# A change to a kernel

A Trainium2 kernel in raw Bass. Each change is traced through the code before it is run; then its result is given, and at the end why.

## The inputs

From the reference program:

~~~python
D_MODEL = 1024
BATCH = 1
SEQ = 256
DEPTH = 1
CHUNK = 64
D_MIX = D_MODEL
ATTN_HEADS = 8
ATTN_KV_HEADS = 2
HEAD_DIM = 64
ATTN_GROUP = ATTN_HEADS // ATTN_KV_HEADS
WINDOW = 128
WIN_CHUNKS = WINDOW // CHUNK
BAND = (WIN_CHUNKS + 1) * CHUNK
D_ATTN = ATTN_HEADS * HEAD_DIM
D_KV = ATTN_KV_HEADS * HEAD_DIM
POOL_WINDOWS = (2, 4, 8, 16)
POOL_GROUPS = len(POOL_WINDOWS)
D_POOL = D_MIX - D_ATTN
POOL_GROUP_DIM = D_POOL // POOL_GROUPS
D_IN = D_ATTN + 2 * D_KV + D_POOL
REL_BUCKETS = 32
REL_MAX_DIST = 128
PEER_KEYS = 128
PEER_EXPERTS = PEER_KEYS * PEER_KEYS
PEER_HEADS = 8
PEER_TOPK = 16
PEER_QDIM = 256
PEER_HALF = PEER_QDIM // 2
PEER_TOKEN_BLOCK = 128
EPS = 1e-6
NEG_INF = -1e30
N_HEADS = 8
HEAD_DIM_2 = D_MODEL // N_HEADS
ATTN_WIDTH = N_HEADS * HEAD_DIM_2
ROT_DIM = HEAD_DIM_2 // 4
ROPE_THETA = 500000.0
MOBA_BLOCK = 256
MOBA_TOPK = 3
Q_CHUNK = 32
LRU_WIDTH = D_MODEL
LRU_BLOCKS = 4
LRU_BLOCK_WIDTH = LRU_WIDTH // LRU_BLOCKS
CONV_WIDTH = 4
LRU_C = 8.0
def setup_inputs(seed=0):
    out = dict(first_inputs(seed))
    for name, value in second_inputs(seed + 1).items():
        if name != "x":
            out[name + "_2"] = value
    return out
def setup_inputs(seed=0):
    import zlib
    import numpy as np
    out = dict(_drawn_inputs(seed))
    spreads = {}
    factors = {'norm1_g': 3.441,
     'q_norm_g': 8.0,
     'k_norm_g': 8.0,
     'attn_sinks': 8.0,
     'pool_scale': 11.863,
     'norm2_g': 56.696,
     'b_rg_a_2': 64.0,
     'b_rg_i_2': 64.0,
     'rel_bias': 3.382,
     'attn_pre_norm_2': 6.232,
     'attn_post_norm_2': 32.027,
     'conv_b_2': 43.223,
     'mlp_pre_norm_2': 28.8,
     'mlp_post_norm_2': 33.855}
    for name, (base, spread) in spreads.items():
        noise = np.random.default_rng([zlib.crc32(name.encode()), seed]).standard_normal(out[name].shape)
        drawn = base * np.exp(spread * noise) if base else spread * noise
        out[name] = jnp.asarray(drawn.astype(out[name].dtype))
    for name, factor in factors.items():
        out[name] = (out[name] * factor).astype(out[name].dtype)
    return out
~~~

## The kernel

This version passes the check below. Parts that the changes do not touch are left out, as marked.

~~~python
import math
from contextlib import ExitStack
import numpy as np
import concourse.bass as bass
from concourse import mybir
F32 = mybir.dt.float32
F32R = mybir.dt.float32r
U32 = mybir.dt.uint32
ALU = mybir.AluOpType
ACT = mybir.ActivationFunctionType
AX = mybir.AxisListType.X
P = 128
SEQ = 256
NT = SEQ // P
D = 1024
NC_ = D // P
# ... lines 17 to 19 left out
HEADS = 8
# ... lines 21 to 28 left out
PH = 8
TOPK = 16
NKEYS = 128
SLOTS = NT * TOPK
TOPK_STAGES = 17
ROT = 32
HD2 = 128
RING = 4
SPLIT = 4
AHEAD = 3
# ... lines 39 to 47 stand in the diff
    a = ap.unsqueeze(axis)
    shape = list(a.shape)
    shape[axis] = n
    return a.broadcast_to(shape)
def build(nc, A, out):
    ctx = ExitStack()
    with ctx:
        def sb(name, shape, dt=F32):
            return ctx.enter_context(nc.sbuf_tensor(name, shape, dt))
        def sem(name):
            return ctx.enter_context(nc.semaphore(name))
        ps = ctx.enter_context(nc.psum_tensor("ps", [P, 8, 512], F32))
        def banks(b, n=1):
            return ps[:, b:b + n, :].rearrange("p b n -> p (b n)")
        ring = sb("ring", [P, RING, 1024])
        x = sb("x", [P, NT, D])
        xn = sb("xn", [P, NT, D])
        w_hl = sb("w_hl", [P, SPLIT, 2, 1024], F32R)
        xT = sb("xT", [P, 2, NC_, SEQ], F32R)
        with nc.sbuf_tensor("arena", [P, 16384], F32) as arena:
            pass
        sb("arena_lower", [P, 12288])
        yT = sb("yT", [P, 2, NC_, SEQ], F32R)
        arena2 = sb("arena2", [P, 6144])
        bias = sb("bias", [P, HEADS, SEQ])
        causal = sb("causal", [P, SEQ])
# ... lines 74 to 83 stand in the diff
        ssq = sb("ssq", [P, NT])
        root_spare = sb("root_spare", [P, 1])
        eps_col = sb("eps_col", [P, 1])
        root = sb("root", [P, NT])
        rinv = sb("rinv", [P, NT])
# ... lines 89 to 100 left out
        def view(buf, at, *dims):
            n = math.prod(dims)
            names = " ".join(f"d{i}" for i in range(len(dims)))
            return buf[:, at:at + n].rearrange(
                f"p ({names}) -> p {names}", **{f"d{i}": v for i, v in enumerate(dims)})
# ... lines 106 to 120 left out
        projT = view(arena, 0, 48, SEQ)
# ... lines 122 to 124 left out
        subk = view(arena2, 4096, 2 * PH, NKEYS)
        xc = view(arena2, 0, 8, SEQ)
        Rg = view(arena2, 2048, 8, SEQ)
# ... lines 128 to 135 stand in the diff
            if b == 0:
                return arena[:, 2560 + 512 * g:3072 + 512 * g]
            if g < 4:
                return arena[:, 2048 + 512 * g:2560 + 512 * g]
# ... lines 140 to 166 left out
        cols_ld, srow_ld, row_ld, cst_ld = map(sem, ("cols_ld", "srow_ld", "row_ld", "cst_ld"))
        rel_st, bias_ld, out_st = map(sem, ("rel_st", "bias_ld", "out_st"))
        w_ready = [sem(f"w_ready{i}") for i in range(RING)]
        w_used, w_hi, w_lo, rgw_ld = map(sem, ("w_used", "w_hi", "w_lo", "rgw_ld"))
        const_ready = sem("const_ready")
        spare_set = sem("spare_set")
        sq_done, root_done, inv_done = map(sem, ("sq_done", "root_done", "inv_done"))
# ... lines 174 to 177 left out
        rg_done, proj_evac, gated_evac = map(sem, ("rg_done", "proj_evac", "gated_evac"))
# ... lines 179 to 181 left out
        s_done, s_evac, mx_step, negm_done, exp_done, den_step, p_done = map(
            sem, ("s_done", "s_evac", "mx_step", "negm_done", "exp_done", "den_step", "p_done"))
        pT_done, pT_evac, pv_done, o_evac, oT_done, aT_done, aT_lo = map(
            sem, ("pT_done", "pT_evac", "pv_done", "o_evac", "oT_done", "aT_done", "aT_lo"))
        mix_added = sem("mix_added")
        spx, spa = sem("spx"), sem("spa")
        sc_done, sc_evac = sem("sc_done"), sem("sc_evac")
        tk = sem("tk")
        ex_done, gates_done = sem("ex_done"), sem("gates_done")
        uv_ready = [sem(f"uv_ready{i}") for i in range(GRING)]
        dots_done, gel_done, w_done, diag_made, v_used = map(
# ... lines 193 to 202 stand in the diff
            eng.sem_inc(passed[eng.engine], 1)
        passed = {nc.gpsimd.engine: sem("passed_pool"), nc.vector.engine: sem("passed_dve")}
        block = ctx.enter_context(nc.Block())
        @block.sync
        def _(sp_):
# ... lines 208 to 212 left out
            with sp_.Fori(0, groups) as j:
                for s in range(RING):
                    sp_.wait_ge(w_lo, j * RING + (s + 1))
                    sp_.dma_start(ring[:, s, :], A["weights"][RING * (j + 1) + s]).then_inc(w_ready[s], 16)
            for n in range(RING * (groups + 1), W_END):
                sp_.wait_ge(w_lo, n - RING + 1)
                sp_.dma_start(ring[:, n % RING, :], A["weights"][n]).then_inc(w_ready[n % RING], 16)
# ... lines 220 to 233 stand in the diff
                               pattern=[[-1, SEQ]], channel_multiplier=1).then_inc(const_ready, 1)
            def split_lo(n, i=None):
                if i is None:
                    pool.wait_ge(w_hi, n + 1)
                else:
                    hold(pool, w_hi, i * 8 + (n + 1))
                pool.tensor_tensor(w_hl[:, n % SPLIT, 1, :], ring[:, n % RING, :],
                                   w_hl[:, n % SPLIT, 0, :].bitcast(F32), ALU.subtract).then_inc(w_lo, 1)
# ... lines 242 to 253 left out
            for h in range(PH):
                pool.wait_ge(tk, (h + 1) * TOPK_STAGES)
# ... lines 256 to 272 stand in the diff
            act.dma_start(pool_w[:], A["pool_w"]).then_inc(srow_ld, 16)
            act.dma_start(subk[:], A["subkeys"]).then_inc(srow_ld, 16)
            def square_sum(t, src):
                act.activation(xn[:, t, :], src, ACT.Square, accum_out=ssq[:, t:t + 1]).then_inc(sq_done, 1)
            def load_root_table():
                act.activation(root_spare[:], root_spare[:], ACT.Sqrt)
            def square_root(r, t):
                act.wait_ge(sq_done, 2 * r + t + 1 if r else 2)
                act.activation(root[:, t:t + 1], ssq[:, t:t + 1], ACT.Sqrt, bias=eps_col[:],
                               scale=1.0 / D).then_inc(root_done, 1)
            def split_hi(n, i=None, step=8):
                def at(value, scale):
                    return value if i is None else i * scale + value
                act.wait_ge(w_ready[n % RING], at(16 * (n // RING + 1), step // RING * 16))
                if n >= SPLIT:
                    act.wait_ge(w_used, at(n - SPLIT + 1, step))
                act.activation(w_hl[:, n % SPLIT, 0, :], ring[:, n % RING, :], ACT.Identity).then_inc(w_hi, 1)
            def evac_xT(k, t, gain, chunks=range(NC_)):
                for c in chunks:
                    if c % 4 == 0:
                        act.wait_ge(tr_done, 4 * k + 2 * t + c // 4 + 1)
                    i = act.activation(xT[:, 0, c, t * P:(t + 1) * P],
                                       banks(2 * t, 2)[:, c * P:(c + 1) * P], ACT.Identity,
                                       scale=1.0 if gain is None else cols[:, gain + c:gain + c + 1])
                    if c % 4 == 3:
# ... lines 298 to 307 stand in the diff
            square_sum(0, x[:, 0, :])
            for t in range(NT):
                square_root(0, t)
# ... lines 311 to 358 left out
            def evac_probT(b):
                for g in range(6):
                    act.wait_ge(pT_done, 6 * b + g + 1)
                    act.copy(prob_group(b, g), banks(4 * b + g % 2)).then_inc(pT_evac, 1)
# ... lines 363 to 408 left out
            def pair_weights(h, p):
# ... lines 410 to 413 left out
                for m in (n, n + 1):
                    if m >= GRING:
                        act.wait_ge(v_used, m - GRING + 1)
                    act.activation(diag[:, m % GRING, :], ident[:], ACT.Identity,
                                   scale=wts[:, m:m + 1]).then_inc(diag_made, 1)
# ... lines 419 to 421 left out
            for h in range(PH):
                for p in range(SLOTS // 2):
# ... lines 424 to 480 stand in the diff
                               ACT.Identity).then_inc(aT_done, 1)
            gate_evacs(8)
# ... lines 483 to 499 stand in the diff
                for m in range(16):
                    if not isinstance(i, int):
                        split_hi(W_MLP + m + AHEAD, i, 16)
                    elif W_MLP + 16 * i + m + AHEAD < W_END:
                        split_hi(W_MLP + 16 * i + m + AHEAD)
                    if m < 8:
                        act.wait_ge(w_used, i * 16 + (W_MLP + m + 1))
                        act.activation(hid[:, m, :], banks((F_UP + m) % 2)[:, 0:SEQ], ACT.Relu).then_inc(proj_evac, 1)
# ... lines 508 to 518 stand in the diff
            act.wait_ge(out_st, 16 * NT)
        @block.vector
        def _(dve):
            def rstd(r, t):
                dve.wait_ge(root_done, 2 * r + t + 1)
                dve.reciprocal(rinv[:, t:t + 1], root[:, t:t + 1]).then_inc(inv_done, 1)
                dve.wait_ge(inv_done, 2 * r + t + 1)
            def normalised(t, with_gain=False):
                if with_gain:
                    dve.scalar_tensor_tensor(out=xn[:, t, :], in0=x[:, t, :], scalar=rinv[:, t:t + 1],
                                             in1=row_gain[:], op0=ALU.mult, op1=ALU.mult).then_inc(xn_done, 1)
                else:
                    dve.tensor_scalar(xn[:, t, :], x[:, t, :], rinv[:, t:t + 1], None,
                                      ALU.mult).then_inc(xn_done, 1)
            def split_lo(pair, c, src):
                return dve.tensor_tensor(pair[:, 1, c, :], src, pair[:, 0, c, :].bitcast(F32), ALU.subtract)
            def evac_xT(k, t, gain, chunks=range(NC_)):
# ... lines 536 to 599 left out
            for t in range(NT):
                dve.wait_ge(qk_scaled, 3 * (t + 1))
                q8 = qn[:, t, 0:4, :].rearrange("p j (k d) -> p (j k) d", d=HD)
                dve.tensor_tensor(q8, q8, bc(small_rows[:, 0:HD], 1, 8), ALU.mult).then_inc(qn_done, 1)
# ... lines 604 to 610 stand in the diff
                dve.wait_ge(pool_step, n + 1)
                dve.tensor_tensor(dst[:, n + 1:, lo:end], src[:, n + 1:, lo:end], src[:, n + 1:, lo - w:end - w],
                                  ALU.add).then_inc(pool_step, 1)
# ... lines 614 to 620 left out
                                  ALU.subtract).then_inc(pdiff_done, 1)
# ... lines 622 to 634 stand in the diff
                    n = 0
# ... lines 636 to 644 left out
                for t in range(NT):
                    dve.wait_ge(exp_done, 2 * b + t + 1)
                    if b == 0:
                        dve.tensor_tensor(den[:, t, :], den[:, t, :], esink[:, t, :], ALU.add).then_inc(den_step, 1)
                        dve.wait_ge(den_step, 2 * t + 1)
                    dve.reciprocal(rden[:, t, :], den[:, t, :]).then_inc(den_step, 1)
# ... lines 651 to 657 stand in the diff
                                  cols[:, C_PS + g:C_PS + g + 1], None, ALU.mult).then_inc(pool_evac, 1)
# ... lines 659 to 763 left out
            def add_experts(t):
                dve.wait_ge(v_used, PH * SLOTS - (NT - 1 - t) * TOPK)
                dve.tensor_tensor(x[:, t, :], x[:, t, :], banks(2 + 2 * t, 2), ALU.add).then_inc(x2_done, 1)
            topk(0)
            make_gates(0)
            for h in range(PH):
# ... lines 770 to 809 stand in the diff
            dve.tensor_tensor(a_sq, a_buf, a_buf, ALU.mult).then_inc(lru_step, 1)
# ... lines 811 to 819 left out
            for c in range(8):
# ... lines 821 to 827 stand in the diff
                c = slice(2 * n, 2 * n + 2)
                split_lo(yT, c, banks(b).rearrange("p (a b) -> p a b", a=2)).then_inc(aT_lo, 1)
            dve.wait_ge(hl_done, 1)
            dve.wait_ge(w_used, W_GATES + 16)
# ... lines 832 to 838 left out
            for m in range(8):
# ... lines 840 to 843 left out
                dve.tensor_tensor(projT[:, 32 + m, :], projT[:, 32 + m, :], projT[:, 40 + m, :],
                                  ALU.add).then_inc(merged_done, 1)
                dve.wait_ge(merged_done, 3 * m + 1)
# ... lines 847 to 862 stand in the diff
                evac_xT(3, t, C_MP)
            with dve.Fori(0, 4) as i:
                for m in range(8):
                    dve.wait_ge(proj_evac, i * 8 + (F_BA + m + 1))
                    dve.tensor_tensor(hid[:, m, :], hid[:, m, :], hid[:, m, :], ALU.mult).then_inc(hid_sq, 1)
                    dve.wait_ge(hid_sq, i * 16 + (2 * m + 1))
                    dve.tensor_copy(yT[:, 0, m, :], hid[:, m, :]).then_inc(hid_sq, 1)
# ... lines 870 to 876 stand in the diff
                pe.wait_ge(xn_done, 2 * k + t + 1)
                for c in range(NC_):
                    i = pe.transpose(banks(2 * t, 2)[:, c * P:(c + 1) * P],
                                     xn[:, t, c * P:(c + 1) * P], ident[:])
                    if c % 4 == 3:
                        i.then_inc(tr_done, 1)
            def weight(n, turn=None):
                pe.wait_ge(w_lo, n + 1 if turn is None else turn * 8 + (n + 1))
                return w_hl[:, n % SPLIT]
            def matmul3(dst, lhs, rhs, start, stop):
                pe.matmul(dst, lhs[0], rhs[0], start=start, stop=False)
                pe.matmul(dst, lhs[0], rhs[1], start=False, stop=False)
                return pe.matmul(dst, lhs[1], rhs[0], start=False, stop=stop)
            def parts(pair, *where):
                return [pair[(slice(None), k) + where] for k in range(2)]
            def product(f, n, rhs, wait, turn=None):
                w = weight(n, turn)
                wait()
                for c in range(NC_):
                    i = matmul3(banks(f % 2)[:, 0:SEQ], parts(w, slice(c * P, (c + 1) * P)), rhs(c),
                                c == 0, c == NC_ - 1)
                i.then_inc(w_used, 1)
            xTc = lambda c: parts(xT, c, slice(None))
            def fresh_xTc(k):
                def chunk(c):
                    if c % 2 == 0:
                        pe.wait_ge(xT_dve, 4 * k + 2 + c // 4 + 1)
                    return xTc(c)
                return chunk
            yTc = lambda c: parts(yT, c, slice(None))
            evacuated = lambda f, turn=None: (lambda: pe.wait_ge(
                proj_evac, f - 1 if turn is None else turn * 8 + (f - 1)))
            def row_product(n, lhs, first, last):
                w = weight(n)
                for t in range(NT):
                    for half in range(2):
# ... lines 913 to 920 stand in the diff
            pe.wait_ge(rel_cp, 1)
            for n in range(4):
                w = weight(W_Q + n)
# ... lines 924 to 1003 left out
            with pe.Fori(0, 2) as i:
# ... lines 1005 to 1016 left out
                for m in range(8):
                    product(F_PQ + m, W_PQ + m, fresh_xTc(1) if m == 0 else xTc, evacuated(F_PQ + m, i), i)
# ... lines 1019 to 1032 stand in the diff
                    pe.wait_ge(diag_made, n + 1)
                    for half in range(2):
                        j = pe.matmul(banks(2 + 2 * t + half), diag[:, n % GRING, :],
# ... lines 1036 to 1069 stand in the diff
                    f = F_RG + 8 * kind + m
                    g, jc = m // 2, m % 2
                    w = rg_w[:, 2 * kind + g // 2, :]
                    pe.wait_ge(proj_evac, f - 1)
                    for ic in range(2):
                        at = (g % 2 * 4 + ic * 2 + jc) * P
# ... lines 1076 to 1086 stand in the diff
            for n, b in enumerate((2, 3, 6, 7)):
                for h in (2 * n, 2 * n + 1):
# ... lines 1089 to 1098 left out
            for m in range(8):
                product(F_BA + m, W_BA + m, yTc,
                        evacuated(F_BA + m) if m < 2 else (lambda: pe.wait_ge(gated_evac, m - 1)))
# ... lines 1102 to 1110 stand in the diff
            for i in range(4):
                for m in range(8):
# ... lines 1113 to 1127 stand in the diff
    large = 8 + (np.log(np.maximum(n, 1).astype(np.float32) / np.float32(8)) / np.float32(math.log(16))
                 * np.float32(8)).astype(np.int32)
    return np.where(rel > 0, 16, 0) + np.where(n < 8, n, np.minimum(large, 15))
def feature_tiles(w):
    k, n = w.shape
    return w.reshape(k // P, P, n // P, P).transpose(2, 1, 0, 3).reshape(n // P, P, k)
def kernel(**inputs):
# ... lines 1135 to 1138 left out
    w2 = g["w_in_2"][0]
# ... lines 1140 to 1144 left out
    stream = [
        w_in[:, 0:512].reshape(4, 2, P, 512).transpose(0, 2, 1, 3).reshape(4, P, 1024),
        w_in[:, 512:768].reshape(2, 4, P, 256).transpose(0, 2, 1, 3).reshape(2, P, 1024),
# ... lines 1148 to 1155 stand in the diff
        feature_tiles(g["w_branch_lru_2"][0]),
        g["w_out_2"][0].reshape(8, P, D),
# ... lines 1158 to 1161 left out
    cols = [column("norm1_g"), column("pool_scale"), column("attn_pre_norm_2"), column("conv_w_2"),
            column("conv_b_2"), column("b_rg_a_2"), column("b_rg_i_2"), column("lru_lambda_2"),
            column("mlp_pre_norm_2")]
# ... lines 1165 to 1174 stand in the diff
        "x": g["x"][0].reshape(NT, P, D).transpose(1, 0, 2),
        "weights": np.concatenate(stream),
# ... lines 1177 to 1183 left out
        "pool_w": g["pool_w"][0].transpose(1, 0, 2),
# ... lines 1185 to 1193 stand in the diff
    nc = _bacc.Bacc("TRN2", target_bir_lowering=False, num_devices=1)
# ... lines 1195 to 1203 left out
~~~

## The check

Each version is built for the chip and then run in the instruction-level simulator with its race detector on. The run must end, and the outputs must be finite and agree with the reference within bounds. A version can fail by a data race, a semaphore race, a deadlock, NaN or inf, wrong values, a read of memory that it has not written, or a refusal by the build. The simulator fills memory that was never written with NaN and refuses most reads of bytes that still belong to an earlier tile.

## Change 1, to the kernel above

~~~diff
--- before.py
+++ after.py
@@ -39,9 +39,9 @@
 SPLIT_FIRST = 27
 GRING = 8
 W_Q, W_KV, W_P, W_OUT, W_PQ = 0, 4, 6, 10, 18
-W_QK2, W_XG2, W_V2, W_GATES = 34, 50, 66, 74
+W_X2, W_QK2, W_G2, W_V2, W_GATES = 34, 42, 58, 66, 74
 W_BA, W_BL, W_OUT2, W_MLP, W_END = 90, 98, 106, 114, 178
-F_P, F_PQ, F_QK2, F_XG2, F_RG, F_GATES = 0, 4, 20, 36, 52, 68
+F_P, F_PQ, F_X2, F_QK2, F_RG, F_G2, F_GATES = 0, 4, 20, 28, 44, 60, 68
 F_BA, F_BL, F_UP = 84, 92, 100
 C_N1, C_PS, C_AP, C_CW, C_CB, C_BA, C_BI, C_LAM, C_MP, C_END = 0, 8, 12, 20, 52, 60, 68, 76, 84, 92
 def bc(ap, axis, n):
@@ -74,10 +74,8 @@
         prob = sb("prob", [P, 3072])
         row_gain = sb("row_gain", [P, D])
         ident = sb("ident", [P, P])
-        zeros = sb("zeros", [P, 512])
         cols = sb("cols", [P, C_END])
         small_rows = sb("small_rows", [P, 2 * HD + HEADS])
-        swap = sb("swap", [ROT, ROT])
         onehot = sb("onehot", [32, REL_N])
         rel_sb = sb("rel_sb", [32, HEADS])
         iota16 = sb("iota16", [P, TOPK])
@@ -128,8 +126,8 @@
         Ig = view(arena2, 4096, 8, SEQ)
         rope_cos = bias[0:ROT, 0, :]
         rope_sin = bias[0:ROT, 1, :]
-        rope_tmp = prob[0:ROT, 0:2048].rearrange("p (h s) -> p h s", h=8)
-        a_buf = projT[:, 0:8, :]
+        swapped = [projT[0:ROT, 16:24, :], prob[0:ROT, 0:2048].rearrange("p (h s) -> p h s", h=8)]
+        a_buf = view(arena, 12288, 8, SEQ)
         a_sq = projT[:, 16:24, :]
         hid = projT[:, 0:8, :]
         def prob_group(b, g):
@@ -193,10 +191,11 @@
             sem, ("dots_done", "gel_done", "w_done", "diag_made", "v_used"))
         x2_done = sem("x2_done")
         v2_act, v2_dve = sem("v2_act"), sem("v2_dve")
-        swp_done, rope_step, rope_done = map(sem, ("swp_done", "rope_step", "rope_done"))
+        swap_ld = [sem(f"swap_ld{n}") for n in range(2)]
+        rope_step, rope_done, g_evac = map(sem, ("rope_step", "rope_done", "g_evac"))
         conv_step, a_done, th_done, lru_step, sqrt_done, hl_done, hid_sq = map(
             sem, ("conv_step", "a_done", "th_done", "lru_step", "sqrt_done", "hl_done", "hid_sq"))
-        gt_step, merged_done = sem("gt_step"), sem("merged_done")
+        gt_step, merged_done, sums_done = sem("gt_step"), sem("merged_done"), sem("sums_done")
         post_step, hid_done = map(sem, ("post_step", "hid_done"))
         def hold(eng, s, value):
             eng.wait_ge(s, value)
@@ -220,14 +219,13 @@
         @block.gpsimd
         def _(pool):
             pool.memset(ident[:], 0.0).then_inc(const_ready, 1)
-            pool.memset(zeros[:], 0.0).then_inc(const_ready, 1)
             pool.memset(causal[:], 0.0).then_inc(const_ready, 1)
             pool.memset(root_spare[:], 0.0).then_inc(spare_set, 1)
             pool.memset(eps_col[:], EPS).then_inc(spare_set, 1)
             pool.iota(iota16[:], [[1, TOPK]], base=0, channel_multiplier=0,
                       allow_small_or_imprecise_dtypes=True).then_inc(const_ready, 1)
             pool.memset(pp[:, :, 0:PAD], 0.0).then_inc(const_ready, 1)
-            pool.wait_ge(const_ready, 5)
+            pool.wait_ge(const_ready, 4)
             pool.affine_select(out=ident[:], in_=ident[:], compare_op=ALU.not_equal, fill=1.0, base=0,
                                pattern=[[-1, P]], channel_multiplier=1).then_inc(const_ready, 1)
             pool.affine_select(out=causal[:], in_=causal[:], compare_op=ALU.is_ge, fill=NEG, base=P,
@@ -256,17 +254,20 @@
                 for c in range(SLOTS):
                     gather(h, c)
                     n = SPLIT_FIRST + c - 1
-                    if h == 0 and SPLIT_FIRST <= n < W_QK2:
+                    if h == 0 and SPLIT_FIRST <= n < W_X2:
                         split_lo(n)
-            with pool.Fori(0, (W_END - W_QK2) // 8) as i:
-                for n in range(W_QK2, W_QK2 + 8):
+                    if h == 1 and c % 4 == 0 and c < 4 * AHEAD:
+                        split_lo(W_X2 + c // 4)
+            for n in range(W_X2 + AHEAD, W_X2 + 8):
+                split_lo(n)
+            with pool.Fori(0, (W_END - W_X2) // 8 - 1) as i:
+                for n in range(W_X2 + 8, W_X2 + 16):
                     split_lo(n, i)
         @block.scalar
         def _(act):
             act.dma_start(cols[:], A["cols"]).then_inc(cols_ld, 16)
             act.dma_start(onehot[:], A["onehot"]).then_inc(cst_ld, 16)
             act.dma_start(rel_sb[:], A["rel_bias"]).then_inc(cst_ld, 16)
-            act.dma_start(swap[:], A["swap"]).then_inc(cst_ld, 16)
             act.dma_start(small_rows[:], A["small_rows"].broadcast_to([P, 2 * HD + HEADS])).then_inc(srow_ld, 16)
             act.dma_start(row_gain[:], A["norm2_g"].broadcast_to([P, D])).then_inc(row_ld, 16)
             act.dma_start(inv_cnt.rearrange("p a b -> p (a b)"), A["inv_cnt"].broadcast_to([P, 4 * SEQ])).then_inc(srow_ld, 16)
@@ -298,10 +299,6 @@
                         i.then_inc(xT_act, 1)
             def evac_proj(f, dst, func=ACT.Identity, bias=0.0):
                 return act.activation(dst, banks(f % 2)[:, 0:SEQ], func, bias=bias)
-            def loop_evac(f0, n0, i, m, dst, func=ACT.Identity):
-                split_hi(n0 + m + AHEAD, i)
-                act.wait_ge(w_used, i * 8 + (n0 + m + 1))
-                act.activation(dst, banks((f0 + m) % 2)[:, 0:SEQ], func).then_inc(proj_evac, 1)
             act.wait_ge(spare_set, 2)
             load_root_table()
             act.wait_ge(x_ld[0], 16)
@@ -424,57 +421,75 @@
                     pair_weights(h, p)
                     if h < PH - 1 and p == 11:
                         gate_exps(h + 1)
-                    if h == PH - 1 and p == 12:
+                    if h == PH - 1 and p == 0:
+                        act.wait_ge(tk, PH * TOPK_STAGES)
+                        act.dma_start(rope_cos, A["rope_cos"]).then_inc(cst_ld, 16)
+                        act.dma_start(rope_sin, A["rope_sin"]).then_inc(cst_ld, 16)
+                        act.dma_start(row_gain[:], A["attn_post"].broadcast_to([P, D])).then_inc(row_ld, 16)
+                    if h == PH - 1 and p == 10:
                         x2_square(0)
+                        square_root(2, 0)
+                    if h == PH - 1 and p in (13, 14):
+                        evac_xT(2, 0, C_AP, range(4 * (p - 13), 4 * (p - 12)))
             load_root_table()
             x2_square(1)
-            for t in range(NT):
-                square_root(2, t)
+            square_root(2, 1)
             act.dma_start(rg_w, A["rg_weights"]).then_inc(rgw_ld, 16)
-            act.dma_start(rope_cos, A["rope_cos"]).then_inc(cst_ld, 16)
-            act.dma_start(rope_sin, A["rope_sin"]).then_inc(cst_ld, 16)
-            act.dma_start(row_gain[:], A["attn_post"].broadcast_to([P, D])).then_inc(row_ld, 16)
-            for t in range(NT):
-                evac_xT(2, t, C_AP)
-            with act.Fori(0, 2) as i:
-                for m in range(8):
-                    loop_evac(F_QK2, W_QK2, i, m, projT[:, bass.ds(i * 8 + m, 1), :].rearrange("p a b -> p (a b)"))
+            evac_xT(2, 1, C_AP)
+            for m in range(8):
+                split_hi(W_X2 + m + AHEAD)
+                act.wait_ge(w_used, W_X2 + m + 1)
+                act.activation(xc[:, m, :], banks((F_X2 + m) % 2)[:, 0:SEQ], ACT.Identity,
+                               scale=cols[:, C_CW + 24 + m:C_CW + 25 + m],
+                               bias=cols[:, C_CB + m:C_CB + m + 1]).then_inc(proj_evac, 1)
+            def swap_rows(n):
+                act.wait_ge(proj_evac, F_QK2 + 8 * n + 8)
+                half = ROT // 2
+                for lo in range(2):
+                    act.dma_start(swapped[n][lo * half:(lo + 1) * half],
+                                  projT[(1 - lo) * half:(2 - lo) * half, 8 * n:8 * n + 8, :]).then_inc(swap_ld[n], 16)
             for m in range(16):
-                split_hi(W_XG2 + m + AHEAD)
-                act.wait_ge(w_used, W_XG2 + m + 1)
-                evac_proj(F_XG2 + m, projT[:, 16 + m, :],
-                          ACT.Identity if m < 8 else ACT.Gelu_apprx_tanh).then_inc(proj_evac, 1)
+                split_hi(W_QK2 + m + AHEAD)
+                if m == 8:
+                    swap_rows(0)
+                act.wait_ge(w_used, W_QK2 + m + 1)
+                evac_proj(F_QK2 + m, projT[:, m, :]).then_inc(proj_evac, 1)
+            swap_rows(1)
             for f in range(16):
                 dst, col = (Rg, C_BA) if f < 8 else (Ig, C_BI)
                 act.wait_ge(rg_done, f + 1)
                 evac_proj(F_RG + f, dst[:, f % 8, :], ACT.Sigmoid,
                           cols[:, col + f % 8:col + f % 8 + 1]).then_inc(proj_evac, 1)
-            exponentials(1, W_V2 + AHEAD)
-            split_hi(W_V2 + AHEAD + 2)
+            split_hi(W_G2 + AHEAD)
             act.wait_ge(proj_evac, F_RG + 16)
             for c in range(8):
                 act.activation(a_buf[:, c, :], Rg[:, c, :], ACT.Exp, scale=s8[:, c:c + 1]).then_inc(a_done, 1)
-                if c == 5:
-                    split_hi(W_V2 + AHEAD + 3)
+                if c % 4 == 3:
+                    split_hi(W_G2 + AHEAD + 1 + c // 4)
             for c in range(8):
                 act.wait_ge(a_done, c + 1)
                 act.activation(Rg[:, c, :], Rg[:, c, :], ACT.Tanh, scale=s8n[:, c:c + 1]).then_inc(th_done, 1)
-                if c == 3:
-                    split_hi(W_V2 + AHEAD + 4)
-            for n in range(W_V2 + AHEAD + 5, W_GATES + AHEAD):
+                if c % 4 == 3:
+                    split_hi(W_G2 + AHEAD + 3 + c // 4)
+            for n in range(W_G2 + AHEAD + 5, W_V2 + AHEAD):
+                split_hi(n)
+            exponentials(1, W_V2 + AHEAD)
+            for n in range(W_V2 + AHEAD + 2, W_GATES + AHEAD):
                 split_hi(n)
             act.wait_ge(w_used, W_V2 + 8)
             act.copy(v2[:, 0, :], banks(4, 2)).then_inc(v2_act, 1)
+            act.wait_ge(g_evac, 8)
+            act.activation(projT[:, 24:32, :], projT[:, 24:32, :], ACT.Gelu_apprx_tanh).then_inc(proj_evac, 8)
             def gate_evacs(first):
                 for m in range(first, first + 8):
                     split_hi(W_GATES + m + AHEAD)
                     act.wait_ge(w_used, W_GATES + m + 1)
                     evac_proj(F_GATES + m, projT[:, 32 + m, :], ACT.Sigmoid).then_inc(proj_evac, 1)
             gate_evacs(0)
+            evac_probT(1)
             act.wait_ge(lru_step, 2)
             act.activation(Rg[:].rearrange("p a b -> p (a b)"), Rg[:].rearrange("p a b -> p (a b)"),
                            ACT.Sqrt).then_inc(sqrt_done, 1)
-            evac_probT(1)
             for n, b in enumerate((2, 3, 6, 7)):
                 act.wait_ge(pv_done, 2 + n + 1)
                 act.activation(yT[:, 0, 2 * n:2 * n + 2, :].rearrange("p a b -> p (a b)"), banks(b),
@@ -483,17 +498,19 @@
             for n in range(W_BA + AHEAD, W_MLP + AHEAD):
                 split_hi(n)
             load_root_table()
-            act.wait_ge(w_used, W_OUT2 + 8)
-            square_sum(0, banks(4, 2))
-            square_sum(1, banks(6, 2))
-            for t in range(NT):
-                square_root(3, t)
-            for t in range(NT):
+            def sums_square(n, t, last):
+                if t == 0:
+                    act.wait_ge(sums_done, n + 1)
+                else:
+                    act.wait_ge(w_used, last)
+                square_sum(t, banks(4 + 2 * t, 2))
+                square_root(3 + 2 * n, t)
+            for t in range(NT):
+                sums_square(0, t, W_OUT2 + 8)
                 act.wait_ge(post_step, 2 * t + 2)
                 act.activation(xn[:, t, :], x[:, t, :], ACT.Square, accum_out=ssq[:, t:t + 1]).then_inc(sq_done, 1)
+                square_root(4, t)
             act.dma_start(row_gain[:], A["mlp_post"].broadcast_to([P, D])).then_inc(row_ld, 16)
-            for t in range(NT):
-                square_root(4, t)
             for t in range(NT):
                 evac_xT(3, t, C_MP)
             def mlp_turn(i):
@@ -508,11 +525,9 @@
             with act.Fori(0, 3) as i:
                 mlp_turn(i)
             mlp_turn(3)
-            act.wait_ge(w_used, W_END)
-            square_sum(0, banks(4, 2))
-            square_sum(1, banks(6, 2))
-            for t in range(NT):
-                square_root(5, t)
+            load_root_table()
+            for t in range(NT):
+                sums_square(1, t, W_END)
             for t in range(NT):
                 act.wait_ge(post_step, 4 + 2 * t + 2)
                 act.dma_start(out[t], x[:, t, :]).then_inc(out_st, 16)
@@ -604,7 +619,7 @@
                 k2 = qn[:, t, 4, :].rearrange("p (k d) -> p k d", d=HD)
                 dve.tensor_tensor(k2, k2, bc(small_rows[:, HD:2 * HD], 1, 2), ALU.mult).then_inc(qn_done, 1)
             dve.wait_ge(proj_evac, 4)
-            dve.wait_ge(const_ready, 5)
+            dve.wait_ge(const_ready, 4)
             end = PAD + SEQ
             dve.tensor_tensor(sumA[:, :, 1:end], pp[:, :, 1:end], pp[:, :, 0:end - 1], ALU.add).then_inc(pool_step, 1)
             for n, (lo, w, src, dst) in enumerate(((3, 2, sumA, sumB), (7, 4, sumB, sumA), (15, 8, sumA, sumB))):
@@ -622,13 +637,15 @@
             def prob_view(t):
                 k = P * (t + 1)
                 return prob[:, 1024 * t:1024 * t + HEADS * k].rearrange("p (h k) -> p h k", h=HEADS)
-            def softmax(b, scale, add):
+            def softmax(b, scale, add, after_scores=()):
                 for t in range(NT):
                     k = P * (t + 1)
                     src = banks(2 if t == 0 else 4, 2 * (t + 1)).rearrange("p (h k) -> p h k", h=HEADS)
                     dve.wait_ge(s_done, 2 * b + t + 1)
                     dve.scalar_tensor_tensor(out=prob_view(t), in0=src, scalar=scale, in1=add(SEQ - k),
                                              op0=ALU.mult, op1=ALU.add).then_inc(s_evac, 1)
+                for m in after_scores:
+                    g_out(m)
                 for t in range(NT):
                     dve.wait_ge(s_evac, 2 * b + t + 1)
                     dve.tensor_reduce(mx[:, t, :], prob_view(t), AX, ALU.max).then_inc(mx_step, 1)
@@ -651,7 +668,7 @@
                     dve.wait_ge(den_step, 2 * t + 2 if b == 0 else 4 + t + 1)
                     dve.tensor_tensor(prob_view(t), prob_view(t), bc(rden[:, t, :], 2, P * (t + 1)),
                                       ALU.mult).then_inc(p_done, 1)
-            dve.wait_ge(const_ready, 8)
+            dve.wait_ge(const_ready, 7)
             for g in range(4):
                 dve.wait_ge(pool_mm, g // 2 * 2 + 2)
                 dve.tensor_scalar(yT[:, 0, 4 + g, :], banks(g // 2)[:, g % 2 * SEQ:(g % 2 + 1) * SEQ],
@@ -770,40 +787,43 @@
                 for p in range(SLOTS // 2):
                     expert_dots(h, p)
                     pair_weights(h, p)
+                    if h == PH - 1 and p == 9:
+                        add_experts(0)
                     if h == PH - 1 and p == 11:
-                        add_experts(0)
+                        rstd(2, 0)
+                        normalised(0)
+                    if h == PH - 1 and p in (13, 14):
+                        evac_xT(2, 0, C_AP, range(4 * (p - 13), 4 * (p - 12)))
                 if h < PH - 1:
                     make_gates(h + 1)
             add_experts(1)
-            for t in range(NT):
-                rstd(2, t)
-                normalised(t)
-            for t in range(NT):
-                evac_xT(2, t, C_AP)
-            dve.wait_ge(cst_ld, 80)
+            rstd(2, 1)
+            normalised(1)
+            evac_xT(2, 1, C_AP)
+            for m in range(8):
+                for back in (1, 2, 3):
+                    if back == 1:
+                        dve.wait_ge(proj_evac, F_X2 + m + 1)
+                    else:
+                        dve.wait_ge(conv_step, 3 * m + back - 1)
+                    dve.scalar_tensor_tensor(out=xc[:, m, back:], in0=banks((F_X2 + m) % 2)[:, 0:SEQ - back],
+                                             scalar=cols[:, C_CW + 8 * (3 - back) + m:C_CW + 8 * (3 - back) + m + 1],
+                                             in1=xc[:, m, back:], op0=ALU.mult, op1=ALU.add).then_inc(conv_step, 1)
+            dve.wait_ge(cst_ld, 64)
             for n in range(2):
                 rows = projT[0:ROT, 8 * n:8 * n + 8, :]
-                if n:
-                    dve.wait_ge(rope_done, n)
-                dve.wait_ge(swp_done, n + 1)
-                dve.tensor_tensor(rope_tmp, banks(4, 4)[0:ROT].rearrange("p (h s) -> p h s", h=8),
-                                  bc(rope_sin, 1, 8), ALU.mult).then_inc(rope_step, 1)
+                dve.wait_ge(swap_ld[n], 32)
+                dve.tensor_tensor(swapped[n], swapped[n], bc(rope_sin, 1, 8), ALU.mult).then_inc(rope_step, 1)
                 dve.tensor_tensor(rows, rows, bc(rope_cos, 1, 8), ALU.mult).then_inc(rope_step, 1)
                 dve.wait_ge(rope_step, 2 * n + 2)
-                dve.tensor_tensor(rows, rows, rope_tmp, ALU.add).then_inc(rope_done, 1)
+                dve.tensor_tensor(rows, rows, swapped[n], ALU.add).then_inc(rope_done, 1)
             dve.wait_ge(rope_done, 2)
-            dve.wait_ge(proj_evac, F_XG2 + 8)
-            for c in range(8):
-                dve.tensor_scalar(xc[:, c, :], projT[:, 16 + c, :], cols[:, C_CW + 24 + c:C_CW + 25 + c],
-                                  cols[:, C_CB + c:C_CB + c + 1], ALU.mult, ALU.add).then_inc(conv_step, 1)
-            for j in (2, 1, 0):
-                back = 3 - j
-                for c in range(8):
-                    dve.wait_ge(conv_step, 8 * back - 7 + c)
-                    dve.scalar_tensor_tensor(out=xc[:, c, back:], in0=projT[:, 16 + c, 0:SEQ - back],
-                                             scalar=cols[:, C_CW + 8 * j + c:C_CW + 8 * j + c + 1],
-                                             in1=xc[:, c, back:], op0=ALU.mult, op1=ALU.add).then_inc(conv_step, 1)
-            softmax(1, HD2 ** -0.5, lambda off: bc(causal[:, off:], 1, HEADS))
+            def g_out(m):
+                dve.wait_ge(w_used, W_G2 + m + 1)
+                dve.tensor_copy(projT[:, 24 + m, :], banks((F_G2 + m) % 2)[:, 0:SEQ]).then_inc(g_evac, 1)
+            for m in range(6):
+                g_out(m)
+            softmax(1, HD2 ** -0.5, lambda off: bc(causal[:, off:], 1, HEADS), (6, 7))
             dve.wait_ge(w_used, W_V2 + 8)
             dve.tensor_copy(v2[:, 1, :], banks(6, 2)).then_inc(v2_dve, 1)
             dve.wait_ge(a_done, 8)
@@ -821,7 +841,7 @@
                 dve.tensor_tensor_scan(xc[:, c, :], a_buf[:, c, :], Ig[:, c, :], 0.0, ALU.mult,
                                        ALU.add).then_inc(lru_step, 1)
             dve.wait_ge(lru_step, 12)
-            dve.wait_ge(proj_evac, F_XG2 + 16)
+            dve.wait_ge(proj_evac, F_G2 + 8)
             dve.tensor_tensor(xc[:], xc[:], projT[:, 24:32, :], ALU.mult).then_inc(hl_done, 1)
             for n, b in enumerate((2, 3, 6, 7)):
                 dve.wait_ge(aT_done, 2 + n + 1)
@@ -847,16 +867,15 @@
                 dve.tensor_copy(yT[:, 0, m, :], projT[:, 32 + m, :]).then_inc(merged_done, 1)
                 dve.wait_ge(merged_done, 3 * m + 2)
                 split_lo(yT, m, projT[:, 32 + m, :]).then_inc(merged_done, 1)
-            def post_norm(r, n):
-                for t in range(NT):
-                    rstd(r, t)
-                    dve.scalar_tensor_tensor(out=xn[:, t, :], in0=banks(4 + 2 * t, 2), scalar=rinv[:, t:t + 1],
-                                             in1=row_gain[:], op0=ALU.mult, op1=ALU.mult).then_inc(post_step, 1)
-                    dve.wait_ge(post_step, 4 * n + 2 * t + 1)
-                    dve.tensor_tensor(x[:, t, :], x[:, t, :], xn[:, t, :], ALU.add).then_inc(post_step, 1)
+            def post_norm(r, n, t):
+                rstd(r, t)
+                dve.scalar_tensor_tensor(out=xn[:, t, :], in0=banks(4 + 2 * t, 2), scalar=rinv[:, t:t + 1],
+                                         in1=row_gain[:], op0=ALU.mult, op1=ALU.mult).then_inc(post_step, 1)
+                dve.wait_ge(post_step, 4 * n + 2 * t + 1)
+                dve.tensor_tensor(x[:, t, :], x[:, t, :], xn[:, t, :], ALU.add).then_inc(post_step, 1)
             dve.wait_ge(row_ld, 32)
-            post_norm(3, 0)
-            for t in range(NT):
+            for t in range(NT):
+                post_norm(3, 0, t)
                 rstd(4, t)
                 normalised(t)
             for t in range(NT):
@@ -870,7 +889,8 @@
                     dve.wait_ge(hid_sq, i * 16 + (2 * m + 2))
                     split_lo(yT, m, hid[:, m, :]).then_inc(hid_done, 1)
             dve.wait_ge(row_ld, 48)
-            post_norm(5, 1)
+            for t in range(NT):
+                post_norm(5, 1, t)
         @block.tensor
         def _(pe):
             def transposes(k, t):
@@ -913,8 +933,21 @@
                         i = matmul3(banks(4 + 2 * t + half), lhs(t), parts(w, slice(half * 512, (half + 1) * 512)),
                                     first, last)
                 i.then_inc(w_used, 1)
-            pe.wait_ge(const_ready, 7)
-            pe.wait_ge(cst_ld, 48)
+            def row_products_by_tile(weights, lhs):
+                for t in range(NT):
+                    for n, (w_at, chunk) in enumerate(weights):
+                        w = weight(w_at)
+                        if t == 0:
+                            lhs(chunk, None)
+                        for half in range(2):
+                            i = matmul3(banks(4 + 2 * t + half), lhs(chunk, t),
+                                        parts(w, slice(half * 512, (half + 1) * 512)), False, n == len(weights) - 1)
+                        if t == 1:
+                            i.then_inc(w_used, 1)
+                    if t == 0:
+                        i.then_inc(sums_done, 1)
+            pe.wait_ge(const_ready, 6)
+            pe.wait_ge(cst_ld, 32)
             pe.matmul(banks(7)[0:HEADS, 0:REL_N], rel_sb[:], onehot[:], start=True, stop=True).then_inc(rel_mm, 1)
             for t in range(NT):
                 transposes(0, t)
@@ -1019,14 +1052,6 @@
                     if m:
                         key_scores(m - 1)
                 key_scores(7)
-            def open_sums(b):
-                for n in range(4):
-                    j = pe.matmul(banks(b + n), zeros[:, 0:P], zeros[:], start=True, stop=False)
-                return j
-            def close_sums(b, count=4):
-                for n in range(count):
-                    j = pe.matmul(banks(b + n), zeros[:, 0:P], zeros[:], start=False, stop=True)
-                return j
             for h in range(PH):
                 for c in range(SLOTS):
                     n, t = h * SLOTS + c, c // TOPK
@@ -1036,34 +1061,18 @@
                                       uv_ring[:, n % GRING, D + half * 512:D + (half + 1) * 512],
                                       start=(h == 0 and c % TOPK == 0), stop=(h == PH - 1 and c % TOPK == TOPK - 1))
                     j.then_inc(v_used, 1)
-            for t in range(NT):
-                transposes(2, t)
-            with pe.Fori(0, 2) as i:
-                for m in range(8):
-                    product(F_QK2 + m, W_QK2 + m, fresh_xTc(2) if m == 0 else xTc, evacuated(F_QK2 + m, i), i)
-            def swapped_rows(n):
-                pe.wait_ge(proj_evac, F_QK2 + 8 * n + 8)
-                if n:
-                    pe.wait_ge(rope_step, 1)
-                for hp in range(4):
-                    i = pe.matmul(banks(4 + hp)[0:ROT], swap[:],
-                                  projT[0:ROT, 8 * n + 2 * hp:8 * n + 2 * hp + 2, :].rearrange("p a b -> p (a b)"),
-                                  start=True, stop=True)
-                i.then_inc(swp_done, 1)
-            swapped_rows(0)
-            for n in range(2):
-                for m in range(8):
-                    product(F_XG2 + 8 * n + m, W_XG2 + 8 * n + m, xTc, evacuated(F_XG2 + 8 * n + m))
-                if n == 0:
-                    swapped_rows(1)
-            pe.wait_ge(rope_done, 2)
-            for t in range(NT):
-                k = P * (t + 1)
-                for h in range(HEADS):
-                    i = pe.matmul(banks(2 if t == 0 else 4, 2 * (t + 1))[:, h * k:(h + 1) * k],
-                                  projT[:, h, t * P:(t + 1) * P], projT[:, 8 + h, 0:k], start=True, stop=True)
-                i.then_inc(s_done, 1)
-            pe.wait_ge(conv_step, 32)
+                    if n == PH * SLOTS - 7:
+                        transposes(2, 0)
+            transposes(2, 1)
+            for m in range(8):
+                f = F_X2 + m
+                product(f, W_X2 + m, fresh_xTc(2) if m == 0 else xTc,
+                        evacuated(f) if m < 2 else (lambda: pe.wait_ge(conv_step, 3 * (m - 1))))
+            for m in range(16):
+                f = F_QK2 + m
+                product(f, W_QK2 + m, xTc,
+                        evacuated(f) if m >= 2 else (lambda: pe.wait_ge(conv_step, 3 * (8 + m - 1))))
+            pe.wait_ge(conv_step, 24)
             pe.wait_ge(rgw_ld, 16)
             for kind in range(2):
                 for m in range(8):
@@ -1076,11 +1085,26 @@
                         i = pe.matmul(banks(f % 2)[:, 0:SEQ], w[:, at:at + P], xc[:, 2 * g + ic, :],
                                       start=(ic == 0), stop=(ic == 1))
                     i.then_inc(rg_done, 1)
+            def g_product(m):
+                product(F_G2 + m, W_G2 + m, xTc,
+                        evacuated(F_G2 + m) if m < 2 else (lambda: pe.wait_ge(g_evac, m - 1)))
+            for m in range(6):
+                g_product(m)
+            pe.wait_ge(rope_done, 2)
+            for t in range(NT):
+                k = P * (t + 1)
+                for h in range(HEADS):
+                    i = pe.matmul(banks(2 if t == 0 else 4, 2 * (t + 1))[:, h * k:(h + 1) * k],
+                                  projT[:, h, t * P:(t + 1) * P], projT[:, 8 + h, 0:k], start=True, stop=True)
+                i.then_inc(s_done, 1)
+            for m in range(6, 8):
+                g_product(m)
             pe.wait_ge(s_evac, 4)
             for c in range(NC_):
                 row_product(W_V2 + c, lambda t: parts(xT, c, slice(t * P, (t + 1) * P)), c == 0, c == 7)
             for m in range(8):
-                product(F_GATES + m, W_GATES + m, xTc, evacuated(F_GATES + m))
+                product(F_GATES + m, W_GATES + m, xTc,
+                        evacuated(F_GATES + m) if m >= 2 else (lambda: pe.wait_ge(g_evac, 6 + m + 1)))
             pe.wait_ge(v2_act, 1)
             pe.wait_ge(v2_dve, 1)
             prob_transposes(1)
@@ -1102,9 +1126,15 @@
             pe.wait_ge(hl_done, 3)
             for m in range(8):
                 product(F_BL + m, W_BL + m, xTc, lambda: pe.wait_ge(gated_evac, 8 + m - 1))
-            for c in range(NC_):
+            for c in range(4):
                 pe.wait_ge(merged_done, 3 * c + 3)
-                row_product(W_OUT2 + c, lambda t: parts(yT, c, slice(t * P, (t + 1) * P)), c == 0, c == 7)
+                row_product(W_OUT2 + c, lambda t: parts(yT, c, slice(t * P, (t + 1) * P)), c == 0, False)
+            def merged_rows(c, t):
+                if t is None:
+                    pe.wait_ge(merged_done, 3 * c + 3)
+                    return None
+                return parts(yT, c, slice(t * P, (t + 1) * P))
+            row_products_by_tile([(W_OUT2 + c, c) for c in range(4, 8)], merged_rows)
             for t in range(NT):
                 transposes(3, t)
             pe.wait_ge(gated_evac, 16)
@@ -1113,15 +1143,21 @@
                     turn = W_MLP + 16 * i
                     product(F_UP + m, turn + m, fresh_xTc(3) if i == 0 and m == 0 else xTc,
                             lambda: pe.wait_ge(proj_evac, 8 * i + F_UP + m - 17))
-                for m in range(8):
+                for m in range(8 if i < 3 else 4):
                     w = weight(turn + 8 + m)
                     pe.wait_ge(hid_done, 8 * i + m + 1)
                     for t in range(NT):
                         for half in range(2):
                             j = matmul3(banks(4 + 2 * t + half), parts(yT, m, slice(t * P, (t + 1) * P)),
                                         parts(w, slice(half * 512, (half + 1) * 512)),
-                                        i == 0 and m == 0, i == 3 and m == 7)
+                                        i == 0 and m == 0, False)
                     j.then_inc(w_used, 1)
+            def hidden_rows(m, t):
+                if t is None:
+                    pe.wait_ge(hid_done, 8 * 3 + m + 1)
+                    return None
+                return parts(yT, m, slice(t * P, (t + 1) * P))
+            row_products_by_tile([(W_END - 8 + m, m) for m in range(4, 8)], hidden_rows)
 def t5_buckets():
     rel = REL_LO + np.arange(REL_N)
     n = np.abs(rel)
@@ -1148,8 +1184,9 @@
         feature_tiles(w_in[:, 768:1280]),
         g["w_out"][0].reshape(8, P, D)[[4, 5, 6, 7, 0, 1, 2, 3]],
         feature_tiles(g["peer_wq"][0]),
+        feature_tiles(w2[:, 3072:4096]),
         feature_tiles(w2[:, 0:2048]),
-        feature_tiles(w2[:, 3072:5120]),
+        feature_tiles(w2[:, 4096:5120]),
         w2[:, 2048:3072].reshape(8, P, D),
         feature_tiles(w2[:, 5120:7168]),
         feature_tiles(g["w_branch_attn_2"][0]),
@@ -1165,10 +1202,6 @@
     inv_freq = (np.float32(500000.0) ** (-np.arange(0, ROT, 2, dtype=np.float32) / np.float32(ROT))).astype(np.float32)
     angle = (np.arange(SEQ, dtype=np.float32)[None] * inv_freq[:, None]).astype(np.float32).astype(np.float64)
     angle = np.concatenate([angle, angle])
-    swap = np.zeros((ROT, ROT), np.float32)
-    for r in range(ROT // 2):
-        swap[r + ROT // 2, r] = -1.0
-        swap[r, r + ROT // 2] = 1.0
     onehot = (np.arange(32)[:, None] == t5_buckets()[None]).astype(np.float32)
     inv_cnt = np.stack([1.0 / np.minimum(np.arange(SEQ) + 1, w) for w in POOL_WINDOWS])
     arrays = {
@@ -1185,9 +1218,8 @@
         "subkeys": g["peer_subkeys"][0].reshape(2 * PH, NKEYS, P).transpose(2, 0, 1),
         "peer_uv": np.concatenate([g["peer_u"][0], g["peer_v"][0]], axis=1),
         "onehot": onehot,
-        "swap": swap,
         "rope_cos": np.cos(angle).astype(np.float32),
-        "rope_sin": np.sin(angle).astype(np.float32),
+        "rope_sin": np.concatenate([-np.sin(angle[:ROT // 2]), np.sin(angle[ROT // 2:])]).astype(np.float32),
         "inv_cnt": inv_cnt.astype(np.float32).reshape(1, -1),
     }
     assert arrays["weights"].shape[0] == W_END
~~~

### Trace

1. The hunks, in order.
- Stream constants: W_X2 34, W_QK2 42, W_G2 58, W_V2 66; F_X2 20, F_QK2 28, F_RG 44, F_G2 60, F_GATES 68.
- `zeros` and `swap` go, and const_ready drops by one.
- `swapped` is projT rows 16:24 and prob; `a_buf` moves to arena 12288.
- Semaphores: `swap_ld[2]`, `g_evac`, `sums_done` in; `swp_done` out.
- Pool: splits 34 to 36 inside head 1, then 37 to 41, then a loop of 17 turns from 42.
- Act: early loads and token-tile 0 work, conv tap on evacuation, row swap by DMA, later Gelu, per-tile norms.
- DVE: early tile 0, conv from PSUM, rope, `g_out`, per-tile post norms.
- PE: `row_products_by_tile`, early transposes, reordered products, sums by tile.
- Host: stream order, sign in `rope_sin`, no swap array.

2. Stream. w_in_2 columns 3072:4096 give 8 tiles, 0:2048 gives 16, 4096:5120 gives 8, v gives 8: 34, 42, 58, 66, 74. The order matches the constants. F: X2 20–27, QK2 28–43, RG 44–59, G2 60–67, GATES 68–83, BA 84: consistent.

3. const_ready. Pool now increments ident, causal, iota and pp before `wait_ge(const_ready, 4)`: 4. The affine selects take it to 6; the old code reached 5, 7 and a DVE wait of 8, so one more increment exists in the left-out lines; 7 now. PE waits 6, DVE 4 and 7. cst_ld: onehot, rel_bias give 32, PE waits 32; rope adds 32, DVE waits 64. Counts agree.

4. Pool splits. Is every index split once, in order? The first group runs to n < 34. At h == 1 the test `c % 4 == 0 and c < 12` sits after the c loop at the for-h level or inside it? Its indentation is that of `if h == 0`, inside the loop; c = 0, 4, 8 give 34, 35, 36. Then 37–41, then 42 onward: (178-34)/8-1 = 17 turns, 42+136 = 178. The Act must supply w_hi for 34–36: previously 34.. were supplied by prior PQ evacuations with AHEAD 3 (18+15+3 = 36). So w_hi reaches 37 before the experts. w_lo increments feed sync's refill with ring 4; more availability. Split lo of 34–36 writes w_hl slots 2, 3, 0; slot reuse was gated for hi by w_used. Sound. In the loop `hold(pool, w_hi, i*8 + (n+1))` with n from 42: turn 0 waits 43; ring and split indices have period 4, turn length 8. Correct.

5. Early loads at h == 7, p == 0. `rope_cos` is in bias; row_gain was the norm2 gain, read in DVE normalised(with_gain) long before; bias is used in the first softmax, before tk. The wait tk = 136 orders behind DVE's topk of the last head, which follows those reads in DVE's order. topk(7) must be issued by DVE before pair (7,0); with make_gates(7) needed for the weights, it is. Whether bias serves as top-k scratch is in left-out lines.

6. Tile 0 experts. c = 0–15 are t = 0, p pairs c = 2p, 2p+1, so tile 0 ends at p = 7. `add_experts(0)` waits v_used ≥ 256-16 = 240, c = 15 of head 7, n = 239. DVE issues it after pair 9; diag for n ≤ 239 needs pairs through 7, so no cycle provided the pipelining of pair_weights lags less than two. Act at p == 10 waits x2_square(0), presumably x2_done. DVE p 11 waits root_done 5, set by `square_root(2,0)` waiting sq_done 5. sq_done counts: rounds 0, 1 give 4, x2_square(0) 5. Act's Square writes xn tile 0 as junk, DVE then writes xn after root_done. The uses of xn tile 0 in expert_dots are already complete for tile 0? Expert dots p 11 are t = 1 and normally read xn[:,1]. Earlier tile 0 dots ended at p = 7; v_used 240 depends on dots through diag, so the Act overwrite after x2_done is behind them.

7. PE `transposes(2, 0)` after n = 249 (c = 25, p = 12). It waits xn_done 5, produced by DVE at p = 11: no cycle with v_used 240. It writes banks 0, 1. Those banks' earlier readers are the query evacuations, finished before the last topk, which head 7's experts need. evac_xT at Act p 13, 14 waits tr_done 9 and 10; PE must have gone through n = 249, requiring diag of pair 12, issued by Act at p = 12 before p 13's evac unless pair_weights lags. If it lags by one pair, pair_weights(h,12) covers pair 11 (n = 246, 247), and Act at p 13 comes after pair_weights(h,13), covering n = 249. Either closes. Does GRING lookahead block? v_used waits are m-7, so Act at n = 251 needs v_used 244. Fine. DVE evacuation likewise follows pair 13. xT's former content served peer_wq products, finished before tk.

8. The removed waits and PSUM: after `transposes(2, 1)` into banks 2, 3: expert sums for t = 0 are in banks 2, 3 and t = 1 in 4, 5. The add of tile 0 precedes xn_done, so 2, 3 are free. transposes(2,1) waits xn_done 6.

9. X2 products, banks 0/1. m = 0 has `evacuated(20)`: proj_evac ≥ 19, and fresh_xTc(2) awaits xT_dve. Transposed data in banks 0, 1 read by both Act and DVE tile 0: does m = 0 wait for Act's evac too? The left-out body of DVE's `evac_xT` depends on Act's high part, with xT_dve counting those after xT_act; the c = 0 wait in fresh_xTc(2) is 4*2+2+0+1 = 11, implying tile 0's both (9, 10) done. Bank 0 and 1 are freed by it. m ≥ 2 waits conv_step 3(m-1), bank of m-2 fully read at 3(m-1): correct. QK2 m = 0 waits 21, m = 1 waits 24: correct. Late binding: `lambda: wait_ge(conv_step, 3*(m-1))` runs immediately, m is current.

10. Convolution. Act writes xc with scale C_CW+24+m and bias, increments proj_evac; DVE waits F_X2+m+1 then three taps with waits 3m+1, 3m+2. At back = 1 the read of the bank follows Act's read, since proj_evac orders it. Tap index 8*(3-back): back 1 → 16, matching old j = 2. The input is PSUM, one operand only. xc is arena2 0; its old content is not shown beyond subk at 4096, done. PSUM read of Act for m+1 versus DVE for m: different banks, and PE m+1 too. Clean.

11. QK2 evacuations. PE m waits `evacuated(F)`: proj_evac ≥ f-1, i.e. f-2 evacuated. Act evacuates to projT m. projT is arena 0 to 12288; arena's uv ring use is over for Act? Act waits w_used, behind v_used in PE. DVE readers of arena in dots also finished, since x2_done. swap_rows(0) waits proj_evac 36, issued when m = 8 after eight evacs: 28+8 = 36 reached. swapped[0] is projT 16:24 rows 0:32, swapped[1] prob.

12. Swap DMA. Rows 16–31 to 0–15 and back, each 16: swap_ld 32, DVE waits 32. rope_sin negative for low half, matching the old swap (out[r] = -in[r+16] for r < 16). Source read versus DVE writes to `rows`: ordered by wait of both. Partition offset 16 is by DMA, legal. One queue semaphore per n, two DMAs on one, waited in full.

13. DVE rope: `swapped[n]` times sin, SBUF both, partition 0. `rope_step` waits 2, 4. The old code waited rope_done between turns only for rope_tmp reuse; now separate buffers. Prob's previous users: first softmax transposes, and perhaps others in unseen lines. `rope_done` 2 precedes scores; softmax writes prob after s_done, behind rope_done. a_sq, projT 16:24, is written after a_done 8 and in DVE order after softmax.

14. a_buf at arena 12288..14336. What else is there? prob_group(b=1): the shown line for g<4 is arena 2048+512g under b = 1, up to 4096; g 4, 5 unseen. Is arena 12288 within v2 or rg_w? The allocator answers: `arena` of 16384 words is released, then `arena_lower` of 12288 and `yT` of 4096 (2·8·256) take its place, so arena 12288 is where `yT` starts. `a_buf`, 2048 words, is exactly `yT[:, 0]`.

15. Who writes `yT[:, 0]` while a_buf lives? Life of a_buf: Act's Exp writes it (a_done 1–8); DVE reads it in `a_sq` (lru_step 1) and in `tensor_tensor_scan(xc[:, c, :], a_buf[:, c, :], ...)`, lru_step up to 12. The Act stream then runs gate_evacs(0), evac_probT(1), `act.wait_ge(lru_step, 2)`, the Sqrt, and directly `act.wait_ge(pv_done, 2 + n + 1)` with `act.activation(yT[:, 0, 2 * n:2 * n + 2, :]...`. For n = 0 it overwrites a_buf chunks 0 and 1.

Is any order to the scans present? lru_step ≥ 2 covers only the square and the step after it. The scans come later than sqrt_done, which this same Act queue has just signalled, so DVE still has the steps to lru_step 4 and eight scans to go. pv_done comes from PE after prob transposes and evac_probT, which Act issues before the Sqrt; those rest on p_done, which DVE emits in softmax(1), ahead of the scans. Lines inside the PE's PV loop are left out, so a wait there cannot be excluded; in the version before, a_buf was projT 0:8 and nothing there needed one. PE's `hl_done` ≥ 3 wait is printed after the BA products, too late. The engines keep separate instruction streams and meet only through semaphores, per the Trainium skill's architecture page. The Act write and the DVE scan read of the same bytes are therefore unordered.

16. Remaining places. g_out: of the six G products, m = 2 to 5 wait on `g_evac ≥ m-1`, and the last two are placed after the scores on both sides, g_out(6), (7) after s_evac issue: no cycle, since s_evac is issued first. Gelu adds 8 to proj_evac after g_evac 8, giving 68 in all; gate product 2 waits 69, met by gate evac 0. Gates m = 0, 1 wait g_evac 7, 8. `row_products_by_tile` holds four weights, 110–113, un-used until t = 1; slots 4, hi splits need w_used only for later ones, so it does not stall. start is False, on an open group begun by c < 4. sums_done 1 then 2 match. square_sum at t = 1 waits the last w_used; sq_done order 7, 8 for round 3 and 4 mixes: rounds 3 and 4 now alternate. square_root(3,0) waits 7, satisfied by its own increment; the tile 0 x-square is the 8th; square_root(4,0) waits 9, but only 8 have occurred when Act reaches it.

17. That last count needs its true sequence. Calls: sums_square(0,0) increments to 7; Square of x tile 0 to 8; `square_root(4, 0)` waits `2*4+0+1` = 9. Act is in order, and the ninth increment, sums_square(0,1)'s square_sum, lies behind it on the same queue. Every printed sq_done increment is in an Act activation; rounds 0 to 2 give 6 provided round 1 has two. Calls printed then are `sums_square(n, t)` using `3 + 2 * n`: round 3 tile 0 waits 7. So Act would wait for ever at 9, on every schedule.

18. Could the extra count exist? Round 2's own wait closes it: square_root(2,0) waits 5 after x2_square(0), square_root(2,1) waits 6 after x2_square(1). If each x2_square adds one and the passing code's later round 5 waits 11, 12 with exactly two per round, the total before round 3 is 6. A surplus would make those earlier waits loose; none is printed. DVE likewise waits root_done 9 in rstd(4,0), while only 7 are set after round 3's tile 0.

19. Weighing. The a_buf overlap is a possible race in lines with one unseen part. The sq_done wait is a certain stop, but execution meets it in the post-norm, after the overlapping accesses have run; a race detector would speak first at the scan. The hang is surest on every schedule, and the overlap stands earlier in time. With both, passing is unlikely; the forecast is that the unordered `yT[:, 0]` write against the scan's read of a_buf is reported first, the stall at 9 being the alternative.

Verdict before the run: it deadlocks (chance of passing: 4 in 100).

### Result

The version failed with a data race.

~~~text
RaceCondition: Single-core race (core 0)
READ(arena) without proper synchronization with prior op WRITE(yT) which is Activation instruction #723, but this READ is only synchronized with Activation instructions through #722.
Prior Instruction I-2840 : ACT Activation wait:S[pv_done]>=3 out=[dt.float32r@yT_set:[[4096, 128], [1, 512]]] in=[dt.float32@ps_set+1024:[[4096, 128], [1, 512]], 0, 1, 0] func=ActivationFunctionType.Identity  update:S[aT_done]++1
Current Instruction I-4938 : DVE TensorScalarPtr wait:S[lru_step]>=4 out=[dt.float32@arena2_set:[[6144, 128], [1, 256]]] in=[dt.float32@arena_set+12288:[[16384, 128], [1, 256]], 0, dt.float32@arena2_set+4096:[[6144, 128], [1, 256]]] op0=AluOpType.mult reverse0=False op1=AluOpType.add reverse1=False apply_transpose=False is_tensor_scalar_addr=False is_scalar_tensor_tensor=True is_tensor_tensor_scan=True negate_second_output=False  update:S[lru_step]++1
~~~

## Trying a fix

Step 15 found this race. The message's `pv_done`>=3 write of `yT` is its attention evacuation; the `arena_set+12288` read behind `lru_step`>=4 is its scan. Act needs `lru_step` 12 before that loop. Steps 17 and 18 found the alternating rounds' count; `root_turn` mends it.

~~~diff
--- before.py
+++ after.py
@@ -198,4 +198,6 @@
         gt_step, merged_done, sums_done = sem("gt_step"), sem("merged_done"), sem("sums_done")
         post_step, hid_done = map(sem, ("post_step", "hid_done"))
+        def root_turn(r, t):
+            return 2 * t + r + 4 if r in (3, 4) else 2 * r + t + 1
         def hold(eng, s, value):
             eng.wait_ge(s, value)
@@ -279,5 +281,5 @@
                 act.activation(root_spare[:], root_spare[:], ACT.Sqrt)
             def square_root(r, t):
-                act.wait_ge(sq_done, 2 * r + t + 1 if r else 2)
+                act.wait_ge(sq_done, root_turn(r, t) if r else 2)
                 act.activation(root[:, t:t + 1], ssq[:, t:t + 1], ACT.Sqrt, bias=eps_col[:],
                                scale=1.0 / D).then_inc(root_done, 1)
@@ -491,4 +493,5 @@
             act.activation(Rg[:].rearrange("p a b -> p (a b)"), Rg[:].rearrange("p a b -> p (a b)"),
                            ACT.Sqrt).then_inc(sqrt_done, 1)
+            act.wait_ge(lru_step, 12)
             for n, b in enumerate((2, 3, 6, 7)):
                 act.wait_ge(pv_done, 2 + n + 1)
@@ -536,7 +539,7 @@
         def _(dve):
             def rstd(r, t):
-                dve.wait_ge(root_done, 2 * r + t + 1)
+                dve.wait_ge(root_done, root_turn(r, t))
                 dve.reciprocal(rinv[:, t:t + 1], root[:, t:t + 1]).then_inc(inv_done, 1)
-                dve.wait_ge(inv_done, 2 * r + t + 1)
+                dve.wait_ge(inv_done, root_turn(r, t))
             def normalised(t, with_gain=False):
                 if with_gain:
~~~

`lru_step` 12 counts the eighth scan, and the scans need nothing from the evacuations behind the new wait, so it orders the write without a cycle, as far as the printed lines show. `root_turn` gives 7, 8, 9, 10 for the alternating rounds, on both engines, and leaves 11 and 12 for round 5. The main risk is a further fault after the scan, which the run has not yet reached, or a left-out dependence of the scans. Chance of passing: 80 in 100.

The patched version passed the check.

The run confirms that the two faults are gone together; neither hunk was run alone, and the patched version was not run on a chip. The wait cures the race. That `lru_step` 12 is the eighth scan rests partly on lines left out before the scans; the message's wait for 4 at the first scan and the printed loop of eight bear it out. It gives up the overlap of the first `yT` copies, and of `gate_evacs(8)` behind them, with the scans. Waits of `lru_step` 6, 8, 10 and 12 inside the loop would hold each copy only for its own chunks.

## Why change 1 failed

A view placed in bytes that another tensor aliases has to be read for the last time before that tensor's next write to those bytes, and where the two run on different engines a semaphore has to order them; the message and the code give this, and the Trainium skill's architecture page agrees that engines meet only through semaphores. Before the change `a_buf` was `projT[:, 0:8, :]`, disjoint from `yT`.

For the second fault, a wait on a running count has to ask for at least the place of the increment that it needs, and for no increment that can come only after the wait. Before the change each post-norm round finished both tiles before the next round began, so `2 * r + t + 1` was the place of the needed increment.

A chip could be harmed by the race: the scan could take attention output as its decay.

The trace in hindsight. Steps 14 and 15 reach the reported pair exactly. Step 19 is right that the overlap "is reported first"; the verdict line after it goes wrong, because it names the deadlock instead. The verdict put a certain later stall above an unordered access that execution meets earlier. The printed order shows this: the `pv_done` copies precede `gate_evacs(8)` and `sums_square` on Act, and `sums_square` waits for `sums_done`, which PE sets only after its wait for `hl_done` 3, behind the scans, so the detector speaks before Act can reach the wait at 9.

Step 19's "possible race" was a fair hedge, since step 15 could not exclude a wait in the left-out lines of PE's PV loop. The message shows that none orders the pair.

The second fault, steps 16 to 18, recounts correctly: 6 + 1 + 1 = 8 increments precede Act's wait for 9. No run showed that stall, because the race stopped the first one. The patched version does not have it: `root_turn(4, 0)` is 8, and `rstd` uses the same numbering.

To carry over. When a scratch view moves into bytes that another tensor aliases, list the other tensor's next writer and check that it is ordered after the scratch's last use, and that the scratch's first write is ordered after the other tensor's last use before it. When a race and a stall are found, forecast the race if both its instructions execute before the stall is reached.
